# A change to a kernel

A Trainium2 kernel in raw Bass. Each change is traced through the code before it is run; then its result is given, and at the end why.

## The inputs

From the reference program:

~~~python
D_MODEL = 1024
BATCH = 1
SEQ = 512
DEPTH = 2
DEC_BATCH = 1
DEC_SEQ = 64
PAST_LEN = 128
CHUNK = 64
N_A = DEPTH // 2
N_B = DEPTH - N_A
RET_HEADS = 4
RET_DK = D_MODEL // RET_HEADS
RET_DV = 2 * RET_DK
RET_V = RET_HEADS * RET_DV
FOX_HEADS = 16
FOX_DH = D_MODEL // FOX_HEADS
FOX_W = FOX_HEADS * FOX_DH
D_FF = 2816
Q_BLOCK = 128
ROPE_BASE = 10000.0
EPS = 1e-6
kernel_name = "yoco_retention_fox_macaron_stream"
_drawn_inputs = setup_inputs
def setup_inputs(seed: int = 0) -> dict:
    key = jax.random.key(seed)
    ks = jax.random.split(key, 24)
    nrm = lambda k, shape, scale: jax.random.normal(k, shape, jnp.float32) * scale
    gain = lambda k, shape: 1.0 + 0.05 * jax.random.normal(k, shape, jnp.float32)
    return {
        'x_prompt': nrm(ks[0], (BATCH, SEQ, D_MODEL), 1.0),
        'x_sample': nrm(ks[1], (DEC_BATCH, DEC_SEQ, D_MODEL), 1.0),
        'state_ret': nrm(ks[2], (N_A, DEC_BATCH, RET_HEADS, RET_DK, RET_DV), 0.1),
        'cache_k': nrm(ks[3], (DEC_BATCH, PAST_LEN, FOX_HEADS, FOX_DH), 1.0),
        'cache_v': nrm(ks[4], (DEC_BATCH, PAST_LEN, FOX_HEADS, FOX_DH), 1.0),
        'cache_logf': jax.nn.log_sigmoid(3.0 + nrm(ks[5], (DEC_BATCH, PAST_LEN, FOX_HEADS), 1.0)),
        'ffn1_g': gain(ks[6], (DEPTH, D_MODEL)),
        'ffn1_w_in': nrm(ks[7], (DEPTH, D_MODEL, 2 * D_FF), D_MODEL ** -0.5),
        'ffn1_w_out': nrm(ks[8], (DEPTH, D_FF, D_MODEL), D_FF ** -0.5),
        'mix_g': gain(ks[9], (DEPTH, D_MODEL)),
        'ffn2_g': gain(ks[10], (DEPTH, D_MODEL)),
        'ffn2_w_in': nrm(ks[11], (DEPTH, D_MODEL, 2 * D_FF), D_MODEL ** -0.5),
        'ffn2_w_out': nrm(ks[12], (DEPTH, D_FF, D_MODEL), D_FF ** -0.5),
        'ret_w_in': nrm(ks[13], (N_A, D_MODEL, 2 * D_MODEL + 2 * RET_V), D_MODEL ** -0.5),
        'ret_gn_g': gain(ks[14], (N_A, RET_V)),
        'ret_w_out': nrm(ks[15], (N_A, RET_V, D_MODEL), RET_V ** -0.5),
        'kv_g': gain(ks[16], (D_MODEL,)),
        'fox_w_kvf': nrm(ks[17], (D_MODEL, 2 * FOX_W + FOX_HEADS), D_MODEL ** -0.5),
        'fox_b_f': jnp.linspace(1.0, 5.0, FOX_HEADS, dtype=jnp.float32) + nrm(ks[18], (FOX_HEADS,), 0.1),
        'fox_w_q': nrm(ks[19], (N_B, D_MODEL, FOX_W), D_MODEL ** -0.5),
        'fox_w_out': nrm(ks[20], (N_B, FOX_W, D_MODEL), FOX_W ** -0.5),
        'final_g': gain(ks[21], (D_MODEL,)),
    }
def setup_inputs(seed=0):
    import zlib
    import numpy as np
    out = dict(_drawn_inputs(seed))
    spreads = {}
    factors = {'state_ret': 6.378, 'cache_logf': 4.347}
    for name, (base, spread) in spreads.items():
        noise = np.random.default_rng([zlib.crc32(name.encode()), seed]).standard_normal(out[name].shape)
        drawn = base * np.exp(spread * noise) if base else spread * noise
        out[name] = __import__('jax').numpy.asarray(drawn.astype(out[name].dtype))
    for name, factor in factors.items():
        out[name] = (out[name] * factor).astype(out[name].dtype)
    return out
~~~

## The kernel

This version passes the check below. Parts that the changes do not touch are left out, as marked.

~~~python
from contextlib import ExitStack
import numpy as np
import concourse.bass as bass
from concourse import mybir
F32 = mybir.dt.float32
F32R = mybir.dt.float32r
BF16 = mybir.dt.bfloat16
I32 = mybir.dt.int32
ALU = mybir.AluOpType
ACT = mybir.ActivationFunctionType
AX_X = mybir.AxisListType.X
P = 128
D = 1024
KD = D // P
TP, TS = 512, 64
T = TP + TS
TA = T // 2
# ... lines 18 to 21 left out
FF_PARTS = [(0, 8), (8, 8), (16, 6)]
LAST = len(FF_PARTS) - 1
HEADS = 4
# ... lines 25 to 27 left out
PAIRS = FOX_HEADS // 2
EPS = 1e-6
# ... lines 30 to 36 stand in the diff
G11, DIF, S2, G12, S1, U22, S4 = range(7)
FACTORS = 7
ENTRY = [4, 5, 6, 0, 1, 2, 3]
RING = 7
BANK = [0, 2, 1, 0, 3, 2, 3]
SUMS = [S1, DIF, S2, S4]
# ... lines 43 to 49 left out
S_PLACE = ({3: (2, 0), 2: (3, 0), 0: (3, 384), 1: (6, 0)}, {3: (4, 0), 2: (5, 0), 0: (5, 384), 1: (7, 0)})
# ... lines 51 to 55 left out
PT_PLACE = (((2, 0), (3, 0), (6, 0)), ((4, 0), (5, 0), (6, 256)))
# ... lines 57 to 59 left out
S_BANK_RET = [5, 7, 4, 6, 5]
# ... lines 61 to 71 left out
C_QDEC = C_TRIS + TS
C_KDEC = C_QDEC + HEADS * TS
# ... lines 74 to 100 left out
def encoder(nc, A, O):
    sections, group0 = [], {}
    def ffn_sections(name):
        for part, (j0, n) in enumerate(FF_PARTS):
# ... lines 105 to 113 left out
    first, units_of, blocks, following, at = {}, {}, {}, {}, 0
    for n, (name, units, kt) in enumerate(sections):
        assert units % 4 == 0
        first[name], units_of[name], blocks[name] = at, units, kt
# ... lines 118 to 129 left out
    def done(g):
        return g - g // KF
    fhi_at = {}
    def comes(g, products):
        for i in products:
            fhi_at[g, i] = len(fhi_at) + 1
# ... lines 136 to 142 stand in the diff
            for a in more:
                comes(a, (G11, DIF))
            comes(g, (U22,))
            for a in more:
                comes(a, (S2,))
            comes(g, (S4,))
            for a in more:
                comes(a, (G12,))
    RET = first["ret"]
    RET_P = [RET, RET + 12, RET + 32, RET + 52]
    RET_O = [RET + 24, RET + 44, RET + 64, RET + 72]
# ... lines 154 to 165 left out
    with ExitStack() as ctx:
        def sem(name):
            return ctx.enter_context(nc.semaphore(name))
        base = nc.sbuf_base + (-nc.sbuf_base) % 64
        place = {"fixed": base}
        def sb(region, name, shape, dt=F32):
            size = int(np.prod(shape[1:])) * mybir.dt.size(dt)
            off = place[region]
            place[region] = off + size + (-size) % 32
            assert place[region] <= nc.sbuf_usable_end, (name, place[region])
            return nc.alloc_sbuf_tensor_at(name, list(shape), dt, offset=off)
# ... lines 177 to 190 left out
        dg = sb("fixed", "dg", [P, T])
        ssq = sb("fixed", "ssq", [P, T])
        sq = sb("fixed", "sq", [P, T])
# ... lines 194 to 207 left out
        acth = sb("ffn", "acth", [P, KD, T], F32R)
        actl = sb("ffn", "actl", [P, KD, T], F32R)
        place["tail"] = place["ffn"]
        u2, u4 = [sb("ffn", n, [P, 2, TA]) for n in ("u2", "u4")]
        place["entry"] = place["ffn"]
        gate = sb("ffn", "gate", [P, 2, T])
# ... lines 214 to 216 left out
        up = sb("ffn", "up", [P, 2, T])
        mix = sb("ffn", "mix", [P, 2, 3, TA])
        xmh = sb("ffn", "xmh", [P, QUADS, 3, TA], F32R)
        xml = sb("ffn", "xml", [P, QUADS, 3, TA], F32R)
        place["ret_last"] = place["ret"]
        rt = sb("ret", "rt", [P, 6, T])
        ogl2 = sb("ret_last", "ogl2", [P, 4, T], F32R)
        place["ret_last"] = place["ret"]
        qk = sb("ret", "qk", [P, 4, T])
# ... lines 226 to 232 stand in the diff
        sp_out = sb("ret_late", "sp_out", [P, 2, DV])
# ... lines 234 to 293 left out
        ps = ctx.enter_context(nc.psum_tensor("ps", [P, 8, 512], F32))
# ... lines 295 to 304 left out
        sums_ready = sem("sums_ready")
        fhi_ready = sem("fhi_ready")
        factor_ready = [sem(f"factor_ready_{n}") for n in names]
        made = [sem(f"made_{n}") for n in names]
        seeded1 = sem("seeded1")
# ... lines 310 to 317 left out
        up_ready = sem("up_ready")
# ... lines 319 to 325 left out
        taken = sem("taken")
# ... lines 327 to 335 left out
        xt_ready = sem("xt_ready")
# ... lines 337 to 346 stand in the diff
        diag_ready = sem("diag_ready")
# ... lines 348 to 350 left out
        gate_ready = sem("gate_ready")
# ... lines 352 to 465 left out
            return ps[:, :, :].rearrange("p b c -> p (b c)")[:, 1024 * (2 + j % 2):1024 * (2 + j % 2) + T]
# ... lines 467 to 472 stand in the diff
                g = closing.get(u - u % 4, None) if isinstance(u, int) else None
                if g is not None:
                    sp.wait_ge(factor_ready[U22 if u % 2 else G12], done(g - 2 + u % 4 // 2))
# ... lines 476 to 478 left out
            def load_pair(g, row, src):
                s = (2 * g + row) % RAW
                units = next((opening[a] for a in (g, g - 1) if a in opening), None)
                if units is None and (g - 2) % KF:
                    sp.wait_ge(factor_ready[U22 if row else G12], done(g - 2))
# ... lines 484 to 490 left out
            def ffn(w_in, w_out, name):
                w_in, w_out = tiles_of(w_in), tiles_of(w_out)
                for part, (j0, n) in enumerate(FF_PARTS):
                    g0, u1 = group0[name, part], first[f"{name}_out{part}"]
                    for i in range(n):
                        for row in range(2):
                            if g0 + i >= 2:
                                load_pair(g0 + i, row, w_in[j0 + i + KF * row])
                    for j in range(KD):
                        load(u1 + j, j, w_out[j][:, j0:j0 + n, :], n)
# ... lines 501 to 523 left out
            def ret_in_loads(u0, hd):
                tiles = [c0 + w * hd + c for c0, w in ((0, 2), (KD, 2), (2 * KD, 4), (4 * KD, 4)) for c in range(w)]
# ... lines 526 to 607 left out
        def factor_hi(act, g, i):
            first_of_all, units = g % KF == 1, opening.get(g - (g % KF == 1))
            if g > 1:
                act.wait_ge(made[i], done(g - 1))
            if units and (i < G12 or not first_of_all):
                act.wait_ge(unit_done, units - (KD - 1 if i < G12 else 1 if i < U22 else 0))
            if first_of_all and i >= G12:
                act.wait_ge(pair_done, 2 * (g // KF) + (1 if i < U22 else 2))
            if i in SUMS:
                act.wait_ge(sums_ready, sums_at(g, i))
            else:
                act.wait_ge(pair_in[(2 * g + (i == U22)) % RAW], 16 * (g // 2 + 1))
            nc.scalar.copy(entry(wh, i), source(g, i)).then_inc(fhi_ready, 1)
        def factor_lo(dve, g, i):
            dve.wait_ge(fhi_ready, fhi_at[g, i])
            nc.vector.tensor_tensor(entry(wl, i), source(g, i), entry(wh, i).bitcast(F32), ALU.subtract) \
                .then_inc(factor_ready[i], 1)
        def weight_sums(dve, g, which):
            a11, a12, a21, a22 = [quarter(g, row, col) for row in range(2) for col in range(2)]
            s1, s3, s2, s4 = [ws[:, n, :, :] for n in range(4)]
            for i in which:
                if i == S1:
                    dve.wait_ge(pair_in[(2 * g) % RAW], 16 * (g // 2 + 1))
                    dve.wait_ge(pair_in[(2 * g + 1) % RAW], 16 * (g // 2 + 1))
                if g > 1:
                    dve.wait_ge(factor_ready[i], done(g - 1))
                if i in (S2, S4):
                    dve.wait_ge(sums_ready, sums_at(g, i) - (2 if i == S2 else 1))
                out, in0, in1, op = {S1: (s1, a21, a22, ALU.add), DIF: (s3, a11, a21, ALU.subtract),
                                     S2: (s2, s1, a11, ALU.subtract), S4: (s4, a12, s2, ALU.subtract)}[i]
                nc.vector.tensor_tensor(out, in0, in1, op).then_inc(sums_ready, 1)
        def pair_hi(act, n, row):
            g, units = KF * n, opening[KF * n]
            if units:
                act.wait_ge(unit_done, units - 1 + row)
            act.wait_ge(pair_in[(2 * g + row) % RAW], 16 * (g // 2 + 1))
            nc.scalar.copy(slot(wh, row, KD), raw[:, (2 * g + row) % RAW, :, :]).then_inc(pair_hi_ready, 1)
        def pair_lo(dve, n, row):
            g = KF * n
            dve.wait_ge(pair_hi_ready, 2 * n + row + 1)
            nc.vector.tensor_tensor(slot(wl, row, KD), raw[:, (2 * g + row) % RAW, :, :], slot(wh, row, KD).bitcast(F32),
                                    ALU.subtract).then_inc(pair_lo_ready, 1)
# ... lines 650 to 684 left out
        def _(act):
            n_x = [0]
            def x_tile(j, gain):
# ... lines 688 to 693 stand in the diff
                return gains[:, first_gain(n) + j:first_gain(n) + j + 1]
            def x_plain(n, j):
                if n == 3 and j >= APART:
                    act.wait_ge(unit_done, first["fox_out"] + KD)
                nc.scalar.activation(xh[:, j, :], h[:, j, :], ACT.Copy, scale=gain_of(n, j)).then_inc(xfhi_ready, 1)
            def x_apart(n, q):
                act.wait_ge(pair_done, 2 * n + 2)
                act.wait_ge(mixed, mixed_at(n, "apart", q))
                nc.scalar.activation(xh[:, q, TA:T], apart_x[:, q % 2, :], ACT.Copy, scale=gain_of(n, q)).then_inc(xfhi_ready, 1)
            def x_scaled(n, q):
                if q >= 2:
                    act.wait_ge(mixed, mixed_at(n, "sums", q - 2))
                nc.scalar.activation(scaled_x[:, q % 2, :], h[:, q, TA:T], ACT.Copy, scale=gain_of(n, q)) \
                    .then_inc(scaled_ready, 1)
            def x_sums(n, q):
                act.wait_ge(mixed, mixed_at(n, "sums", q))
# ... lines 710 to 729 stand in the diff
                    def activated(g):
                        act.wait_ge(prod_ready, g + 1)
                        nc.scalar.copy(acth[:, g - g0, :], up[:, g % 2, :]).then_inc(act_hi, 1)
                    def gated(g):
                        act.wait_ge(gate_ready, g + 1)
                        nc.scalar.activation(gate[:, g % 2, :], gate[:, g % 2, :], ACT.Silu).then_inc(silu_ready, 1)
                    def bank(g, i):
                        return ps[:, 4 * (g % 2) + BANK[i], 0:TA]
                    def summed(g):
                        act.wait_ge(made[S1], done(g))
                        if done(g) > 2:
                            act.wait_ge(late_ready, done(g) - 2)
                        nc.scalar.copy(u4[:, g % 2, :], bank(g, S1)).then_inc(u4_ready, 1)
                    a0 = g0 + (part == 0)
                    for g in range(a0, g0 + n):
                        more = g < g0 + n - 1
# ... lines 746 to 755 stand in the diff
                        if g == g0 + 2 and part == 0 and entry is not None:
# ... lines 757 to 759 left out
                        factor_hi(act, g, U22)
                        act.wait_ge(made[S2], done(g))
                        if g >= 2:
                            act.wait_ge(up_ready, g - 1)
                        if g == a0 and part == 0:
                            act.wait_ge(rstd_ready, rstds[name])
                        nc.scalar.copy(bank(g, S1), bank(g, S2)).then_inc(seeded2, 1)
                        nc.scalar.copy(u2[:, g % 2, :], bank(g, S2)).then_inc(u2_ready, 1)
# ... lines 768 to 776 left out
                    split_hi(act, u1, u1 // 4, 0, n)
                    gated(g0 + n - 1)
                    activated(g0 + n - 1)
                    split_hi(act, u1 + 1, u1 // 4, 1, n)
                    def take_out(i, s):
# ... lines 782 to 787 stand in the diff
            def token_major(j):
                act.wait_ge(yt_done, j + 1)
                nc.scalar.copy(ytok[:, 0:4, P * j:P * j + P], ps[:, 4 + 2 * (j % 2), :].rearrange("p (i d) -> p i d", i=4)) \
                    .then_inc(ytok_ready, 1)
                nc.scalar.copy(ytok[0:TS, 4, P * j:P * j + P], ps[0:TS, 5 + 2 * (j % 2), 0:P]).then_inc(ytok_ready, 1)
# ... lines 793 to 799 left out
            nc.scalar.copy(gains[:, 0:G_MIX], ps[:, 0, 0:G_MIX]).then_inc(gains_ready, 1)
            act.wait_ge(gains_ready, 1)
            def turned(j):
                if j % 2 == 0:
                    act.wait_ge(xt_ready, j + 1)
                    nc.scalar.copy(h[:, j, :], x_slot(j)).then_inc(h0_act, 1)
# ... lines 806 to 836 left out
            def head(hd):
# ... lines 838 to 840 left out
                def values(t):
# ... lines 842 to 844 left out
                    at = C_KDEC + TT * hd + t
# ... lines 846 to 882 left out
                for c in range(2):
                    act.wait_ge(sp_done, 2 * hd + c + 1)
                    nc.scalar.copy(sp_out[:, c, :], ps[:, SP_BANK[c], :]).then_inc(sp_copied, 1)
# ... lines 886 to 889 left out
                for f in range(4):
# ... lines 891 to 893 left out
                    nc.scalar.copy((ogh if hd < HEADS - 1 else ogh2)[:, f, :], ogt[:, f, :]).then_inc(ogh_ready, 1)
            for hd in range(HEADS):
                head(hd)
            for n in range(KD):
                u = RET_O[HEADS - 1] + n
                if n < KD - 2:
# ... lines 900 to 912 stand in the diff
            def take_kv(n0):
                def take(i, s):
                    n = n0 + 4 * i + s
                    if n == 3:
                        act.wait_ge(fwp_ready, 2)
                        nc.scalar.copy(fwh[:, :, :], fwp[:, :, :]).then_inc(fwh_ready, 1)
# ... lines 919 to 970 left out
            def copy_third(t, e):
                bank, c0 = PT_PLACE[e][2]
# ... lines 973 to 1004 left out
            def take_fox(i, s):
                n = 4 * i + s
                act.wait_ge(taken, first["fox_out"] + n + 1)
                if n in (2, 3):
# ... lines 1009 to 1014 stand in the diff
                        x_scaled(3, n - QUADS + 2)
# ... lines 1016 to 1018 left out
            def first_row(eng, g, which):
                if which == 2:
                    pair_hi(eng, 3, 0)
# ... lines 1022 to 1033 left out
        def _(dve):
            n_x, n_norm, n_newton = [0], [0], [0]
            def x_tile(j, gain):
                n_x[0] += 1
                dve.wait_ge(xhi_ready, n_x[0])
                nc.vector.scalar_tensor_tensor(xl[:, j, :], h[:, j, :], gains[:, gain + j:gain + j + 1],
                                               xh[:, j, :].bitcast(F32), ALU.mult, ALU.subtract).then_inc(x_ready, 1)
            def gain_of(n, j):
                at = (G_FFN1, G_FFN2)[n % 2] + KD * (n // 2) + j
# ... lines 1043 to 1047 left out
            def x_apart(n, q):
                if q >= 2:
                    dve.wait_ge(xfactor_ready, x_at[n, "apart", q - 2])
                nc.vector.tensor_tensor(apart_x[:, q % 2, :], h[:, q, TA:T], h[:, q, 0:TA], ALU.subtract).then_inc(mixed, 1)
# ... lines 1052 to 1055 left out
            def x_mix(n, q):
                e, o, m = h[:, q, :], h[:, QUADS + q, :], mix[:, q % 2, :, :]
                dve.wait_ge(scaled_ready, QUADS * n + q + 1)
                if q >= 2:
                    dve.wait_ge(xfactor_ready, x_at[n, "sums", q - 2])
                nc.vector.scalar_tensor_tensor(m[:, 0, :], o[:, TA:T], gain_of(n, QUADS + q), scaled_x[:, q % 2, :],
                                               ALU.mult, ALU.subtract).then_inc(mixed, 1)
                dve.wait_ge(mixed, mixed_at(n, "sums", q) - 2)
                nc.vector.scalar_tensor_tensor(m[:, 1, :], e[:, 0:TA], gain_of(n, q), m[:, 0, :],
                                               ALU.mult, ALU.add).then_inc(mixed, 1)
                dve.wait_ge(mixed, mixed_at(n, "sums", q) - 1)
                nc.vector.scalar_tensor_tensor(m[:, 2, :], o[:, 0:TA], gain_of(n, QUADS + q), m[:, 1, :],
                                               ALU.mult, ALU.subtract).then_inc(mixed, 1)
            def x_sums(n, q):
                dve.wait_ge(xfhi_ready, x_at[n, "sums", q])
                nc.vector.tensor_tensor(xml[:, q, :, :], mix[:, q % 2, :, :], xmh[:, q, :, :].bitcast(F32),
                                        ALU.subtract).then_inc(xfactor_ready, 1)
# ... lines 1073 to 1102 left out
            def take_rstd_apart():
# ... lines 1104 to 1106 left out
                dve.wait_ge(rstd_ready, n_norm[0])
# ... lines 1108 to 1111 left out
            def take_scaled(u, s, j, gain, ring, held=up):
                dve.wait_ge(unit_done, u + 1)
                if n_scaled[0] >= 2:
                    dve.wait_ge(taken, u - 1)
                y = held[:, n_scaled[0] % 2, :]
                n_scaled[0] += 1
                nc.vector.scalar_tensor_tensor(y, unit_psum(s, ring), 0.5, rstd[:, :], ALU.mult, ALU.mult).then_inc(scaled, 1)
                dve.wait_ge(scaled, n_scaled[0])
                nc.vector.tensor_tensor(h[:, j, :], h[:, j, :], y, ALU.add).then_inc(taken, 1)
                if gain is not None:
                    x_tile(j, gain)
            def take_h(u, s, j, scale, gain, ring=2):
                dve.wait_ge(unit_done, u + 1)
                nc.vector.scalar_tensor_tensor(h[:, j, :], unit_psum(s, ring), scale, h[:, j, :],
# ... lines 1126 to 1131 stand in the diff
                if j == KD - 1:
                    nc.vector.tensor_tensor(sq7[:, :], h[:, j, :], h[:, j, :], ALU.mult).then_inc(sq7_ready, 1)
                if j >= 2:
                    dve.wait_ge(yt_done, j - 1)
                nc.vector.tensor_scalar(yT[:, j % 2, :], h[:, j, :], gains[:, G_FIN + j:G_FIN + j + 1], None, ALU.mult) \
# ... lines 1137 to 1156 stand in the diff
                x_apart(n, 0)
                x_apart(n, 1)
                for q in range(QUADS):
# ... lines 1160 to 1165 stand in the diff
                for part, (j0, n) in enumerate(FF_PARTS):
                    g0, u1 = group0[name, part], first[f"{name}_out{part}"]
                    def bank(g, i):
                        return ps[:, 4 * (g % 2) + BANK[i], 0:TA]
                    def late(g):
                        dve.wait_ge(made[DIF], done(g))
                        dve.wait_ge(u4_ready, done(g))
# ... lines 1173 to 1176 left out
                    def early(g):
                        dve.wait_ge(made[U22], done(g))
                        dve.wait_ge(u2_ready, done(g))
                        nc.vector.tensor_tensor(up[:, g % 2, 0:TA], bank(g, U22), u2[:, g % 2, :], ALU.add) \
                            .then_inc(up_ready, 1)
                    def gates(g):
                        dve.wait_ge(made[G12], done(g))
                        dve.wait_ge(made[S4], done(g))
# ... lines 1185 to 1198 left out
                    a0 = g0 + (part == 0)
# ... lines 1200 to 1229 left out
                    split_lo(dve, u1, None, 0, n)
                    early(g0 + n - 1)
                    gates(g0 + n - 1)
                    gated(g0 + n - 1)
# ... lines 1234 to 1243 stand in the diff
            nc.vector.memset(ssx[:, :], 1.0).then_inc(setup, 1)
# ... lines 1245 to 1258 left out
            dve.wait_ge(h0_act, QUADS)
# ... lines 1260 to 1265 left out
            def head(hd):
# ... lines 1267 to 1304 left out
                def keys(t):
# ... lines 1306 to 1310 left out
                    at = C_KDEC + TT * hd + t
# ... lines 1312 to 1326 left out
                def gated(f):
                    at = G_GN + 4 * hd + f
# ... lines 1329 to 1390 left out
                for c in range(2):
                    dve.wait_ge(sn_done, 2 * hd + c + 1)
                    nc.vector.scalar_tensor_tensor(s0[:, c, :], s0[:, c, :], const[:, C_GCH + hd:C_GCH + hd + 1],
                                                   ps[:, SN_BANK[c], :], ALU.mult, ALU.add).then_inc(sn_ready, 1)
# ... lines 1395 to 1411 left out
            for n in range(KD):
# ... lines 1413 to 1425 stand in the diff
            ffn("ffn2_0", G_KV)
# ... lines 1427 to 1517 left out
            def max_heads(t):
                dve.wait_ge(keys_in[t % 2], 16 * KEY_LOADS * (t // 2 + 1))
                for e, i in MAX_ORDER:
                    dve.wait_ge(qk_done, 7 * t + S_SCORED[e][i])
                    bank, c0 = S_PLACE[e][i]
# ... lines 1523 to 1574 left out
            prompt_lo(PAIRS - 1)
            sample_lo(PAIRS - 1)
# ... lines 1577 to 1587 stand in the diff
                        x_plain(3, j)
            def first_row(eng, g, which):
                if which == 2:
# ... lines 1591 to 1596 stand in the diff
            n_tail = [1]
            def tail(instruction):
# ... lines 1599 to 1602 left out
            nc.vector.tensor_scalar(tv[:, 0:4], ps[:, 0, 0:4], 1.0 / D, EPS, ALU.mult, ALU.add).then_inc(tail_step, 1)
# ... lines 1604 to 1606 left out
            for _ in range(3):
                tail(nc.vector.tensor_tensor(tn[:, :], ty[:, :], ty[:, :], ALU.mult))
                tail(nc.vector.scalar_tensor_tensor(tn[:, :], tn[:, :], -0.5, tv[:, :], ALU.mult, ALU.mult))
                tail(nc.vector.scalar_tensor_tensor(ty[:, :], tn[:, :], 1.5, ty[:, :], ALU.add, ALU.mult))
            assert n_tail[0] == TAIL_STEPS
            dve.wait_ge(ytok_ready, 2 * KD)
            for t in TAIL_DVE:
                o = ytok[0:ROWS[t], t, :]
# ... lines 1615 to 1649 stand in the diff
            def head_loads(hd):
                pool.dma_start(dm[:, :], A["decay_mask"][hd]).then_inc(head_in, 16)
                pool.dma_start(s0[:, :, :], state[hd]).then_inc(head_in, 16)
            def rope(hd, a):
                pool.wait_ge(taken, RET_P[hd] + 2 * a + 2)
# ... lines 1655 to 1659 left out
                nc.gpsimd.tensor_tensor(qk[:, 2 * a + 1, :], rt[:, 4, :], rt[:, 5, :], ALU.add).then_inc(rope_pool, 1)
                pool.wait_ge(rope_pool, 2 * hd + a + 1)
            def decayed_queries(hd):
# ... lines 1663 to 1665 left out
                for c in range(2):
                    at = C_QDEC + TS * hd
# ... lines 1668 to 1684 left out
            for hd in range(HEADS - 1):
                rope(hd + 1, 0)
                store_states(hd)
# ... lines 1688 to 1696 stand in the diff
            keys_out = kT_dram.rearrange("(t p) n -> t p n", p=P)
            for name, n0 in (("k", 0), ("v", KD)):
                out_p = O[f"{name}_prompt"][0].rearrange("(i p) (t e) d -> t p i (e d)", p=P, e=2)
                out_s = O[f"{name}_sample"][0].rearrange("n (t e) d -> t n (e d)", e=2)
                with pool.Fori(0, KD // 2) as i:
                    for b in range(2):
                        t = 2 * i + b
                        if name == "k":
                            apart(pool)
                            pool.wait_ge(taken, first["k"] + t + 1)
                            pool.dma_start(keys_out[t], kvt[:, b, :]).then_inc(kT_stored[b], 16)
                        apart(pool)
# ... lines 1709 to 1717 stand in the diff
                pool.wait_ge(kv_stored[n], 32 * KD)
            pool.wait_ge(f_stored, 32)
        @block.tensor
        def _(pe):
            def product(out, terms, start, stop):
                for n, (w, x) in enumerate(terms):
# ... lines 1724 to 1729 left out
            def unit(u, s, kt, mh, ml, before_block=None, ring=2, behind=None, release=None):
                pe.wait_ge(lo_ready, u + 1)
                behind = ring if behind is None else behind
                if not (isinstance(u, int) and u < behind):
                    pe.wait_ge(taken, u - behind + 1)
# ... lines 1735 to 1743 left out
            n_x, n_norm, n_act = [0], [1], [0]
            def x_arrives():
                n0 = n_x[0]
                n_x[0] += KD
# ... lines 1748 to 1754 stand in the diff
                mm.then_inc(msum_ready, 1)
            def spread_rstd(k, bank=4):
                if k == SPREAD_AT:
                    pe.wait_ge(diag_ready, TT * n_norm[0])
# ... lines 1759 to 1765 stand in the diff
            def factor_block(b, i, q):
                out = ps[:, 4 * b + BANK[i], 0:TA]
                e = 4 * ENTRY[i] + q
                begins = i in (G11, DIF)
# ... lines 1770 to 1774 left out
                if q == QUADS - 1:
                    mm.then_inc(made[i], 1)
            def block_product(n, g, b, i, arrives=False):
                pe.wait_ge(factor_ready[i], g - n)
                if not (isinstance(g, int) and g < 2):
                    if i == G11:
# ... lines 1781 to 1787 stand in the diff
                if i in (U22, S4):
                    pe.wait_ge(late_ready, g - n)
                for q in range(QUADS):
                    if arrives:
# ... lines 1792 to 1796 left out
            def plain_pair(n, units, norm, turn, midway):
                for row in range(2):
                    if units:
                        pe.wait_ge(taken, units if n == 2 and row else units - 1)
# ... lines 1801 to 1812 left out
            def factors(name, part, norm=False, turn=None, midway=None):
                n, g0, groups = FFNS.index(name), group0[name, part], FF_PARTS[part][1]
                units = opening[g0]
                if part == 0:
                    plain_pair(n, units, norm, turn, midway)
                    if name == "ffn1_1":
# ... lines 1819 to 1828 stand in the diff
                        block_product(n, g0, 0, i)
                    pe.wait_ge(taken, units)
# ... lines 1831 to 1836 left out
            def settled(name, part, u):
                g = group0[name, part] + FF_PARTS[part][1]
                if u < 4:
                    pe.wait_ge(gate_ready, g - 1 + u // 2)
                    pe.wait_ge(up_ready, g - 1 + u // 2)
# ... lines 1842 to 1846 left out
            def last_out(name, n0, n):
# ... lines 1848 to 1857 left out
                for j in range(KD):
                    settled("ffn2_1", LAST, 2 if j == 1 else j)
                    unit(u0 + j, j % 4, n, acth, actl, (lambda k: pe.wait_ge(act_ready, n0 + k + 1)) if j == 0 else None)
# ... lines 1861 to 1867 stand in the diff
                    nc.tensor.matmul(ps[0:r, 0, t:t + 1], ssq[:, P * t:P * t + r], ones[:, 0:1], start=True, stop=False)
# ... lines 1869 to 1871 left out
            def ffn(name, norm=True, arrives=None, midway=None):
                for part, (j0, n) in enumerate(FF_PARTS):
                    factors(name, part, norm and part == 0, arrives if part == 0 else None, midway if part == 0 else None)
                    n0 = n_act[0]
                    n_act[0] += n
                    if name == "ffn2_1" and part == LAST:
                        last_out(f"{name}_out{part}", n0, n)
                    else:
                        units(f"{name}_out{part}", acth, actl, lambda k: pe.wait_ge(act_ready, n0 + k + 1),
                              lambda j: settled(name, part, j))
# ... lines 1882 to 1904 left out
            def head(hd):
# ... lines 1906 to 1931 left out
                def scores(t):
                    bank = S_BANK_RET[t]
# ... lines 1934 to 2096 left out
            def scores(t):
# ... lines 2098 to 2104 left out
                for order, masks in zip(S_ORDER, MASK_ORDER):
                    for e, i in order:
                        r = slice(TS * e, TS * e + TS)
                        bank, c0 = S_PLACE[e][i]
                        nc.tensor.matmul(ps[:, bank, c0:c0 + KEYS[i]], qT[r, t % 4, P * i:P * i + P], kTp[r, b, 0:KEYS[i]],
                                         start=True, stop=False)
                    for e, i in masks:
                        bank, c0 = S_PLACE[e][i]
# ... lines 2113 to 2126 left out
            def turn_weights(t, e):
                pe.wait_ge(p_ready, 3 * t + e + 1)
                for n, blocks_n in enumerate(PT_BLOCKS):
                    bank, c0 = PT_PLACE[e][n]
# ... lines 2131 to 2227 left out
~~~

## The check

Each version is built for the chip and then run in the instruction-level simulator with its race detector on. The run must end, and the outputs must be finite and agree with the reference within bounds. A version can fail by a data race, a semaphore race, a deadlock, NaN or inf, wrong values, a read of memory that it has not written, or a refusal by the build. The simulator fills memory that was never written with NaN and refuses most reads of bytes that still belong to an earlier tile. The race detector takes semaphore waits and drains, with what follows from them, as order. Queue order serves between TensorE's matmuls and transposes, except in the row-tile case below; on another engine it does not order a compute instruction's write after an earlier compute instruction's read, whatever the distance. It also counts as data races, when nothing orders them, two engines on one PSUM bank and 32-partition quadrant, reads included; two matmuls from different row tiles of one tiling mode into one bank and quadrant; and two Pool instructions in which different Q7 cores both read or both write the same 16 partitions, the cores being counted from each operand's start partition. A wait on an engine's compute instruction covers its earlier compute instructions. Most reads of SBUF or PSUM bytes last written under another tensor's name are refused, padding included.

## Change 1, to the kernel above

~~~diff
--- before.py
+++ after.py
@@ -30,7 +30,6 @@
 RAW, SPLIT = 4, 2
 DEEP = 4
 SPREAD_AT = 6
-SQUARES_AT = 4
 TAIL_STEPS = 13
 FFNS = ("ffn1_0", "ffn2_0", "ffn1_1", "ffn2_1")
 QUADS = KD // 2
@@ -136,7 +135,7 @@
     for (name, part), g0 in group0.items():
         last = g0 + FF_PARTS[part][1] - 1
         a0 = g0 + (part == 0)
-        comes(a0, (G11, DIF, S2, G12, S1))
+        comes(a0, (G11, DIF, S2, G12, S1) if part else (G11, G12, S2, DIF, S1))
         for g in range(a0, last + 1):
             more = (g + 1,) if g < last else ()
             comes(g, (S1,) if g > a0 else ())
@@ -226,7 +225,6 @@
         ogh2 = sb("ret_last", "ogh2", [P, 4, T], F32R)
         place["ret_last"] = place["ret"]
         ogh = sb("ret", "ogh", [P, 4, T], F32R)
-        hsq = sb("ret_last", "hsq", [P, KD // 2, T])
         place["ret_late"] = place["ret_low"] = place["ret"]
         sT = sb("ret", "sT", [P, 1280 + TS])
         sTl = sb("ret_low", "sTl", [P, 1280 + TS], F32R)
@@ -337,10 +335,11 @@
         h0_act = sem("h0_act")
         h0_dve = sem("h0_dve")
         ssx_ready = sem("ssx_ready")
-        hsq_ready = sem("hsq_ready")
         xhi_ready = sem("xhi_ready")
         x_ready = sem("x_ready")
         sq_step = sem("sq_step")
+        squared = sem("squared")
+        sq_added = sem("sq_added")
         ssq_ready = sem("ssq_ready")
         msum_ready = sem("msum_ready")
         newton = sem("newton")
@@ -467,6 +466,12 @@
         def apart(eng):
             eng.wait_ge(setup, 1)
         rstds = {"ffn1_0": 1, "ffn2_0": 3, "ffn1_1": 4, "ffn2_1": 6}
+        def squares_in(norm, j):
+            return ssq if j == 0 else (sq, dg)[j % 2]
+        def squared_at(norm, j):
+            return KD * norm + j + 1
+        def added_at(norm, j):
+            return (KD - 1) * norm + j
         @block.sync
         def _(sp):
             def load(u, s, src, kt):
@@ -688,6 +693,12 @@
                 n_x[0] += 1
                 nc.scalar.activation(xh[:, j, :], h[:, j, :], ACT.Copy, scale=gains[:, gain + j:gain + j + 1]) \
                     .then_inc(xhi_ready, 1)
+            def square(norm, j):
+                if j == 0 and norm:
+                    act.wait_ge(msum_ready, norm)
+                if j >= 3:
+                    act.wait_ge(sq_added, added_at(norm, j - 2))
+                nc.scalar.activation(squares_in(norm, j)[:, :], h[:, j, :], ACT.Square).then_inc(squared, 1)
             def first_gain(n):
                 return (G_FFN1, G_FFN2)[n % 2] + KD * (n // 2)
             def gain_of(n, j):
@@ -710,20 +721,21 @@
                 nc.scalar.copy(xmh[:, q, :, :], mix[:, q % 2, :, :]).then_inc(xfhi_ready, 1)
             def enter(n, pairs):
                 g = KF * n + 1
+                factor_hi(act, g, G11)
                 for q in pairs:
                     x_sums(n, q)
                     if q + 2 < QUADS:
                         x_scaled(n, q + 2)
-                    if q == pairs[min(1, len(pairs) - 1)]:
-                        factor_hi(act, g, G11)
-                if not pairs:
-                    factor_hi(act, g, G11)
-                for i in (DIF, S2, G12, S1):
+                for i in (G12, S2, DIF, S1):
                     factor_hi(act, g, i)
-                for q in range(QUADS):
-                    x_apart(n, q)
                 act.wait_ge(pair_done, 2 * n + 2)
                 nc.scalar.copy(up[:, 0, :], pair_psum(2)).then_inc(up_ready, 1)
+                x_apart(n, 0)
+                x_apart(n, 1)
+                act.wait_ge(made[G11], done(g))
+                nc.scalar.copy(ps[:, 4 + BANK[S2], 0:TA], ps[:, 4 + BANK[G11], 0:TA]).then_inc(seeded1, 1)
+                x_apart(n, 2)
+                x_apart(n, 3)
             def ffn(name, gain, entry=None):
                 for part, (j0, n) in enumerate(FF_PARTS):
                     g0, u1 = group0[name, part], first[f"{name}_out{part}"]
@@ -746,10 +758,11 @@
                         if g > a0:
                             summed(g - 1)
                             factor_hi(act, g, S1)
-                        act.wait_ge(made[G11], done(g))
-                        if g >= 2:
-                            act.wait_ge(gate_ready, g - 1)
-                        nc.scalar.copy(bank(g, S2), bank(g, G11)).then_inc(seeded1, 1)
+                        if g > a0 or part:
+                            act.wait_ge(made[G11], done(g))
+                            if g >= 2:
+                                act.wait_ge(gate_ready, g - 1)
+                            nc.scalar.copy(bank(g, S2), bank(g, G11)).then_inc(seeded1, 1)
                         if more:
                             factor_hi(act, g + 1, G11)
                             factor_hi(act, g + 1, DIF)
@@ -782,6 +795,7 @@
                         if part == LAST and gain is not None:
                             act.wait_ge(taken, u1 + 4 * i + s + 1)
                             x_tile(4 * i + s, gain)
+                            square({"ffn1_0": 0, "ffn2_0": 2, "ffn1_1": 3}[name], 4 * i + s)
                         if part == LAST and gain is None and 4 * i + s >= 2:
                             token_major(4 * i + s - 2)
                     section(act, f"{name}_out{part}", split_hi, take_out, lead=lead_hi)
@@ -900,13 +914,12 @@
                     split_hi(act, u + 2, (u + 2) // 4, (u + 2) % 4, ret_blocks(u + 2))
                 if n == KD - 1:
                     pair_hi(act, 1, 0)
-                    pair_hi(act, 1, 1)
                 act.wait_ge(taken, RET_O[HEADS - 1] + n + 1)
                 x_plain(1, n)
-                if n >= KD // 2:
-                    nc.scalar.activation(hsq[:, n - KD // 2, :], h[:, n, :], ACT.Square).then_inc(hsq_ready, 1)
+                square(1, n)
                 if n in (2, 3):
                     x_scaled(1, n - 2)
+            pair_hi(act, 1, 1)
             enter(1, range(QUADS))
             act.wait_ge(sp_stored, 16 * HEADS)
             ffn("ffn2_0", G_KV)
@@ -1009,6 +1022,7 @@
                     x_scaled(3, n - 2)
                 if n < APART:
                     x_plain(3, n)
+                square(4, n)
                 if QUADS <= n < KD - 1:
                     x_sums(3, n - QUADS)
                     if n < APART:
@@ -1126,6 +1140,12 @@
                                                ALU.mult, ALU.add).then_inc(taken, 1)
                 if gain is not None:
                     x_tile(j, gain)
+            def add_square(norm, j):
+                dve.wait_ge(squared, squared_at(norm, j))
+                if j > 1:
+                    dve.wait_ge(sq_added, added_at(norm, j - 1))
+                add = nc.vector.tensor_tensor(ssq[:, :], ssq[:, :], squares_in(norm, j)[:, :], ALU.add)
+                add.then_inc(sq_added, 1)
             def take_last(u, j, s):
                 take_scaled(u, s, j, None, 2, y7)
                 dve.wait_ge(taken, u + 1)
@@ -1137,20 +1157,25 @@
                     .then_inc(y_ready, 1)
             def enter(n, pairs, roots=None):
                 g = KF * n + 1
-                for q in pairs[:2]:
+                for at, q in enumerate(pairs):
                     x_mix(n, q)
-                    x_sums(n, q)
-                weight_sums(dve, g, (S1, DIF, S2))
-                factor_lo(dve, g, G11)
-                for q in pairs[2:]:
-                    x_mix(n, q)
-                    x_sums(n, q)
-                factor_lo(dve, g, DIF)
+                    if at == 0:
+                        weight_sums(dve, g, (S1, DIF, S2))
+                    else:
+                        x_sums(n, q - 1)
+                    if at == 1:
+                        factor_lo(dve, g, G11)
+                if len(pairs) < 2:
+                    if not pairs:
+                        weight_sums(dve, g, (S1, DIF, S2))
+                    factor_lo(dve, g, G11)
                 if roots is not None:
                     roots()
+                if pairs:
+                    x_sums(n, pairs[-1])
+                factor_lo(dve, g, G12)
                 factor_lo(dve, g, S2)
-                weight_sums(dve, g, (S4,))
-                factor_lo(dve, g, G12)
+                factor_lo(dve, g, DIF)
                 if roots is not None:
                     take_rstd_apart()
                 factor_lo(dve, g, S1)
@@ -1160,6 +1185,7 @@
                     x_apart_lo(n, q)
                     if q + 2 < QUADS:
                         x_apart(n, q + 2)
+                weight_sums(dve, g, (S4,))
                 dve.wait_ge(pair_done, 2 * n + 1)
                 nc.vector.tensor_tensor(gate[:, 0, :], pair_psum(0), rstd[:, :], ALU.mult).then_inc(gate_ready, 1)
             def ffn(name, gain, entry=None):
@@ -1234,10 +1260,20 @@
                     activated(g0 + n - 1)
                     split_lo(dve, u1 + 1, None, 1, n)
                     def take_out(i, s):
+                        j = 4 * i + s
                         if part == LAST and gain is None:
-                            take_last(u1 + 4 * i + s, 4 * i + s, s)
-                        else:
-                            take_scaled(u1 + 4 * i + s, s, 4 * i + s, gain if part == LAST else None, DEEP)
+                            take_last(u1 + j, j, s)
+                            return
+                        take_scaled(u1 + j, s, j, None, DEEP)
+                        if part == LAST:
+                            norm = {"ffn1_0": 0, "ffn2_0": 2, "ffn1_1": 3}[name]
+                            if j:
+                                x_tile(j - 1, gain)
+                            if j > 1:
+                                add_square(norm, j - 1)
+                            if j == KD - 1:
+                                x_tile(j, gain)
+                                add_square(norm, j)
                     section(dve, f"{name}_out{part}", split_lo, take_out, lead=lead_lo)
             nc.vector.memset(ones[:, :], 1.0).then_inc(setup, 1)
             nc.vector.memset(nv[:, :], 1.0).then_inc(setup, 1)
@@ -1413,13 +1449,16 @@
                 u = RET_O[HEADS - 1] + n
                 if n < KD - 2:
                     split_lo(dve, u + 2, None, (u + 2) % 4, ret_blocks(u + 2))
-                take_h(u, n, n, 1.0, None, DEEP)
                 if n == KD - 1:
                     pair_lo(dve, 1, 0)
-                    pair_lo(dve, 1, 1)
+                take_h(u, n, n, 1.0, None, DEEP)
                 if n:
                     x_plain(1, n - 1)
+                if n > 1:
+                    add_square(1, n - 1)
             x_plain(1, KD - 1)
+            pair_lo(dve, 1, 1)
+            add_square(1, KD - 1)
             dve.wait_ge(sn_stored, 16 * HEADS)
             dve.wait_ge(unit_done, RET_O[HEADS - 1] + 1)
             enter(1, range(QUADS), lambda: token_rstd(6))
@@ -1577,11 +1616,14 @@
             def take_fox(i, s):
                 n = 4 * i + s
                 take_h(first["fox_out"] + n, s, n, 1.0, None, DEEP)
+                if n > 1:
+                    add_square(4, n - 1)
+                if QUADS <= n < KD - 1:
+                    dve.wait_ge(taken, first["fox_out"] + n + 1)
+                    x_mix(3, n - QUADS)
                 if n < APART:
                     x_plain(3, n)
                 if QUADS <= n < KD - 1:
-                    dve.wait_ge(taken, first["fox_out"] + n + 1)
-                    x_mix(3, n - QUADS)
                     x_sums(3, n - QUADS)
                 if n == KD - 1:
                     for j in range(APART, KD):
@@ -1591,6 +1633,7 @@
                     pair_lo(eng, 3, 0)
             section(dve, "fox_out", split_lo, take_fox, lead=first_row)
             pair_lo(dve, 3, 1)
+            add_square(4, KD - 1)
             nc.vector.memset(tv[:, :], 1.0).then_inc(tail_step, 1)
             enter(3, (3,), lambda: token_rstd(6))
             ffn("ffn2_1", None)
@@ -1615,35 +1658,22 @@
                 nc.vector.tensor_scalar(o, o, ty[0:ROWS[t], t:t + 1], None, ALU.mult).then_inc(y_dve, 1)
         @block.gpsimd
         def _(pool):
-            n_sq, n_norm = [0], [1]
-            def sum_squares(ready, tiles=KD, squared=KD):
-                if n_norm[0] > 1:
-                    pool.wait_ge(msum_ready, n_norm[0] - 1)
+            def sum_squares(ready, tiles):
+                pool.wait_ge(msum_ready, 5)
                 for j in range(tiles):
-                    square = sq[:, :]
-                    if j < squared:
-                        ready(j)
-                        out = sq if j else ssq
-                        nc.gpsimd.tensor_tensor(out[:, :], h[:, j, :], h[:, j, :], ALU.mult).then_inc(sq_step, 1)
-                        n_sq[0] += 1
-                        pool.wait_ge(sq_step, n_sq[0])
-                    else:
-                        pool.wait_ge(hsq_ready, j - squared + 1)
-                        square = hsq[:, j - squared, :]
+                    ready(j)
+                    out = sq if j else ssq
+                    nc.gpsimd.tensor_tensor(out[:, :], h[:, j, :], h[:, j, :], ALU.mult).then_inc(sq_step, 1)
+                    pool.wait_ge(sq_step, 2 * j if j else 1)
                     if j:
-                        add = nc.gpsimd.tensor_tensor(ssq[:, :], ssq[:, :], square, ALU.add)
+                        add = nc.gpsimd.tensor_tensor(ssq[:, :], ssq[:, :], sq[:, :], ALU.add)
                         if j < tiles - 1:
                             add.then_inc(sq_step, 1)
-                            n_sq[0] += 1
-                            pool.wait_ge(sq_step, n_sq[0])
+                            pool.wait_ge(sq_step, 2 * j + 1)
                         else:
                             add.then_inc(ssq_ready, 1)
-                            n_norm[0] += 1
             def h_taken(u0):
                 return lambda j: pool.wait_ge(taken, u0 + j + 1)
-            def ffn(name):
-                sum_squares(h_taken(first[f"{name}_out{LAST}"]), KD - 1 if name == "ffn2_1" else KD)
-            ffn("ffn1_0")
             state = A["state_ret"][0, 0].rearrange("h (c p) e -> h p c e", p=P)
             state_p = O["state_ret_prompt"][0, 0].rearrange("h (c p) e -> h p c e", p=P)
             state_s = O["state_ret_sample"][0, 0].rearrange("h (c p) e -> h p c e", p=P)
@@ -1688,9 +1718,6 @@
                 rope(hd + 1, 1)
                 decayed_queries(hd + 1)
             store_states(HEADS - 1)
-            pool.wait_ge(taken, RET_O[HEADS - 1] + SQUARES_AT + 1)
-            sum_squares(h_taken(RET_O[HEADS - 1]), squared=KD // 2)
-            ffn("ffn2_0")
             pool.wait_ge(unit_done, first["k"])
             pool.dma_start(fw[:, :, :], A["fox_w_kvf"][:, 2 * D:].rearrange("(k p) h -> p k h", p=P)).then_inc(fw_in, 16)
             pool.dma_start(clf[:, :], A["cache_logf"][0]).then_inc(fw_in, 16)
@@ -1709,9 +1736,7 @@
                         pool.wait_ge(kvtok_ready, 2 * (n0 + t) + 2)
                         pool.dma_start(out_p[t], kvtok[:, b, 0:4, :]).then_inc(kv_stored[b], 16)
                         pool.dma_start(out_s[t], kvtok[0:TS, b, 4, :]).then_inc(kv_stored[b], 16)
-            ffn("ffn1_1")
-            sum_squares(h_taken(first["fox_out"]))
-            ffn("ffn2_1")
+            sum_squares(h_taken(first[f"ffn2_1_out{LAST}"]), KD - 1)
             pool.wait_ge(sp_stored, 16 * HEADS)
             pool.wait_ge(sn_stored, 16 * HEADS)
             for n in range(2):
@@ -1748,7 +1773,7 @@
                 return lambda k: pe.wait_ge(x_ready, n0 + k + 1)
             def sum_partitions(bank=4):
                 n_norm[0] += 1
-                pe.wait_ge(ssq_ready, n_norm[0] - 1)
+                pe.wait_ge(sq_added, (KD - 1) * (n_norm[0] - 1))
                 for t in range(TT):
                     mm = nc.tensor.matmul(ps[0:ROWS[t], bank, t:t + 1], ssq[:, P * t:P * t + ROWS[t]], ones[:, 0:1],
                                           start=True, stop=True)
@@ -1759,7 +1784,8 @@
                     for a, z in CUTS:
                         mm = nc.tensor.matmul(pair_psum(bank)[:, a:z], ones[:, :], dg[:, a:z], start=True, stop=True)
                     mm.then_inc(spread, 1)
-            def spread_apart():
+            def spread_apart(g):
+                pe.wait_ge(up_ready, g + 1)
                 pe.wait_ge(diag_ready, TT * n_norm[0])
                 nc.tensor.matmul(ps[:, 2, 0:TS], ones[:, :], dg[:, TP:T], start=True, stop=True)
                 nc.tensor.matmul(ps[:, 7, :], ones[:, :], dg[:, 0:TP], start=True, stop=True).then_inc(spread, 1)
@@ -1781,7 +1807,7 @@
                         pe.wait_ge(gate_ready, g - 1)
                     if i == DIF:
                         pe.wait_ge(up_ready, g - 1)
-                if i == S2:
+                if i == S2 or i == G12 and arrives:
                     pe.wait_ge(seeded1, g - n)
                 if i == S1:
                     pe.wait_ge(seeded2, g - n)
@@ -1819,10 +1845,10 @@
                         pe.wait_ge(kvtok_ready, 4 * KD)
                     for bank in {"ffn1_0": (5,), "ffn1_1": (5, 7)}.get(name, ()):
                         nc.tensor.matmul(ps[:, bank, 0:TA], xh[:, 0, 0:P], xh[:, 0, 0:TA], start=True, stop=True)
-                    for i in (G11, DIF, S2, G12, S1):
+                    for i in (G11, G12, S2, DIF, S1):
                         block_product(n, g0 + 1, 1, i, True)
                         if i == G11 and norm:
-                            spread_apart()
+                            spread_apart(g0)
                 else:
                     pe.wait_ge(taken, units - 2)
                     for i in (G11, DIF, S2, G12, S1):
@@ -1861,7 +1887,7 @@
                     if j:
                         turn(j - 1)
                 pe.wait_ge(sq7_ready, 1)
-                pe.wait_ge(ssq_ready, n_norm[0])
+                pe.wait_ge(ssq_ready, 1)
                 pe.wait_ge(taken, u0 + KD)
                 for t in range(TT):
                     r = ROWS[t]
~~~

### Trace

1. The diff, hunk by hunk.
- `SQUARES_AT` goes. For part 0 the `fhi_at` order becomes G11, G12, S2, DIF, S1.
- Buffer `hsq` and semaphore `hsq_ready` go. Semaphores `squared` and `sq_added` come, with helpers that place the squares in `ssq`, `sq` and `dg`.
- ACT gains `square`. ACT `enter` is reordered, and the first `seeded1` copy (bank 4 to bank 5) moves into it.
- The ACT ret loop and `take_fox` call `square`; `pair_hi(act, 1, 1)` leaves the loop.
- DVE gains `add_square`. DVE `enter` is reordered: G12 lo comes early and the S4 weight sum comes last.
- The DVE ffn `take_out`, ret loop and `take_fox` call `add_square`; `x_tile` lags by one.
- Pool keeps one `sum_squares`, for the tail.
- PE waits on `sq_added` and `ssq_ready, 1`; `spread_apart` waits on `up_ready`; G12 waits on `seeded1`; block order is G11, G12, S2, DIF, S1.

2. Are the new counts consistent? `squared_at` is 8*norm+j+1. `added_at` is 7*norm+j. For norm 0 the adds j=1..7 leave `sq_added` at 7. `sum_partitions` raises `n_norm` from 1 to 2 and waits for 7*1 = 7. For norm 4 both sides give 35. In `take_out`, j=2 adds square 1, j=5 adds 4, and j=7 adds 6 and then 7, so all seven occur. The counts agree.

3. Is `ssq`, `sq` or `dg` overwritten early? `square` at j=3 writes `dg`, last holding j=1, after `added_at(norm, 1)`. At j=7 it waits for the add of 5. `square(norm, 0)` writes `ssq` after `msum_ready, norm`, which is PE's read of the previous norm. `square(norm, 1)` writes `dg` after a `taken` count from DVE. DVE's earlier work included taking rstd from the spread that read `dg`; the spread waits themselves are partly left out. DVE's own diagonal writes to `dg` follow the statistics from PE, which waited for the last add. `add_square` for j>1 waits for the previous add, which covers the same-engine read after write that the Trainium skill warns of on VectorE. These accesses are ordered as far as printed.

4. Do the moved loops lock up? ACT at ret n=5 waits for the add of square 3, issued by DVE in iteration 4. DVE at n=7 runs `pair_lo(dve, 1, 0)` before `take_h`; the matching `pair_hi` stands in ACT's n=7 trip before its wait on `taken`, and needs `units - 1` units done, which excludes the last. `pair_hi(act, 1, 1)` after the loop matches `pair_lo(dve, 1, 1)` after `x_plain(1, KD - 1)`. No cycle shows.

5. Pool's tail: `msum_ready, 5` means all five norms have been read from `ssq`. `sq_step` goes 1; 2, 3; 4, 5; and so on, and the waits are 1, 2*j, 2*j+1. j=6 raises `ssq_ready` to 1, as PE expects. This closes.

6. Does the new `enter` order fit the PE? ACT's order G11, G12, S2, DIF, S1 matches `comes`. ACT's G12 hi waits for `pair_done` 2n+1, which the plain pair supplies without help from S2. PE runs G11 and then `spread_apart`, which waits for `up_ready` g0+1, incremented by ACT after `pair_done` 2n+2. DVE takes rstd, then does `factor_lo` for S1, then `x_apart`. ACT's `x_apart` 0 and 1 come next and then `seeded1`, which frees G12. G12 shares bank 0 of its half with G11 (`BANK` 0), and the added wait `i == G12 and arrives` protects ACT's seed read. No cycle and no bank clash there.

7. `mix` uses two slots. `x_mix` of q=2 waits for the xfactor of sums 0, and `x_sums(n, 0)` is issued in the trip q=1. For `pairs = (3,)` the trip does `x_mix`, the weight sums, G11, the roots, and then `x_sums`. This is in order.

8. Does the moved `weight_sums(dve, g, (S4,))` still read live bytes? S4 is `a12 - s2`, where a12 is `quarter(g, 0, 1)`. S1's waits on `pair_in` for rows 0 and 1 show that the quarters lie in the loaded `raw` tiles. a12 belongs to row 0, slot (2g)%4.

9. Who refills that slot? `load_pair(g, row, src)` uses `s = (2 * g + row) % RAW` with RAW = 4, so group g+2 reuses group g's slots. Its printed guard is `sp.wait_ge(factor_ready[U22 if row else G12], done(g - 2))`. For ffn1_0 take g=3, row 0: s = 6%4 = 2. Group 1's row 0 is 2%4 = 2, the same slot. Neither 3 nor 2 is a part start, and (3-2)%22 = 1 is nonzero, so the wait is `factor_ready[G12] >= done(1) = 1`.

10. Before the change, DVE issued the S4 sum and then `factor_lo(dve, g, G12)`. A wait on G12 covered the earlier S4 read, so the refill was safe. Now DVE issues G12, S2, DIF, the rstd step, S1, the apart work, and only then S4. `factor_ready[G12]` reaches 1 well before S4 reads a12. SP may then start the DMA into slot 2 while DVE still has to read it.

11. Does another wait hold SP back? `load_pair(2, 1)` precedes it and uses slots of group 0 (s = 5%4 = 1), so it does not depend on group 1's S4. SP reaches g=3 row 0 before U22 of group 1 is needed. Lines 484 to 490 are left out; no printed line there adds an order on `sums_ready`. The same holds at g=25 against group 23 (22 counts, slot 50%4 = 2 = 46%4). On HWDGE a DMA runs independently of the compute queues, and here only a semaphore wait on SP would order the refill behind DVE's read.

12. Would the effect be wrong values first? If the DMA lands first, S4 takes group 3's a12, which is finite and wrong. The detector, however, reports the unordered write and read whichever comes first. S1, DIF and S2 are summed before G12, and U22 still guards row 1, so only S4 is exposed.

13. Weighing: the squares, semaphore counts and PE order hold. The S4 sum, moved behind the G12 factor whose semaphore frees its source slot, leaves a DMA write against a DVE read in SBUF with no order. It is met in the first feed-forward block. The forecast is a data race, subject only to the left-out lines of `load_pair`.

Verdict before the run: it fails with a data race (chance of passing: 12 in 100).

### Result

The version failed with a data race.

~~~text
RaceCondition: Single-core race (core 0)
READ(raw_52) without proper synchronization with prior op WRITE(raw_52) that updates pair_in2 to 32, but this READ only waited on pair_in2 >= 16. The prior op is SDMA packets on HWDGE queue of SP (qSPDynamicHW) engines 0,1,2,3,4,5,6,7,8,9,10,11,12,13,14,15 (#17 on engine 0).
Prior Instruction I-175 :  SP DMACopy wait:S[factor_ready_G12]>=1 out=[dt.float32@raw_52_set+2048:[[4096, 128], [128, 8], [1, 128]]] in=[dt.float32@in_ffn1_w_in_set+384:[[5632, 128], [720896, 8], [1, 128]]] queue=qSPDynamicHW mode=Copy oob_is_err=True cce_op=AluOpType.bypass single_packet=False ant_dge_precooked=True  update:S[pair_in2]+=16
Current Instruction I-5945 : DVE TensorTensor wait:S[sums_ready]>=3 out=[dt.float32@ws_55_set+1536:[[2048, 128], [1, 512]]] in=[dt.float32@raw_52_set+2560:[[4096, 128], [1, 512]], dt.float32@ws_55_set+1024:[[2048, 128], [1, 512]]] op=AluOpType.subtract  update:S[sums_ready]++1
~~~

## Trying a fix

Steps 8 to 10 found it: I-175 is SP's refill of `raw` after `factor_ready_G12` >= 1, and I-5945 is the DVE S4 sum reading a12 under `pair_in2`. The S4 sum must again precede `factor_lo(dve, g, G12)`, which needs no later refill.

~~~diff
--- before.py
+++ after.py
@@ -1174,4 +1174,5 @@
                 if pairs:
                     x_sums(n, pairs[-1])
+                weight_sums(dve, g, (S4,))
                 factor_lo(dve, g, G12)
                 factor_lo(dve, g, S2)
@@ -1186,5 +1187,4 @@
                     if q + 2 < QUADS:
                         x_apart(n, q + 2)
-                weight_sums(dve, g, (S4,))
                 dve.wait_ge(pair_done, 2 * n + 1)
                 nc.vector.tensor_tensor(gate[:, 0, :], pair_psum(0), rstd[:, :], ALU.mult).then_inc(gate_ready, 1)
~~~

The G12 increment now follows the S4 read on DVE, so SP's wait covers it in all four blocks. The S4 sum waits only for DVE's own S2 sum and, from n = 1, the previous group's S4 factor, so no cycle arises, and the four sums keep their order in `sums_ready`. The remaining risk is a second fault in left-out lines, such as the reuse of `dg` or the counts of `mixed`, which the early stop may have hidden. Chance of passing: 80 in 100.

The patched version passed the check.

The run confirms the order: with the S4 sum before the G12 factor, SP's wait covers the read of a12. The patch cures the fault with no wait added, though the patched version was not run on a chip. It gives up the late place of the S4 sum, so the G12 factor again stands behind it.

## Why change 1 failed

The rule: of the reads on the engine that raises a semaphore, a wait on it covers only those issued no later than the instruction that raises it; a later read needs some other order before the refill. It comes from the code and the checker's stated rule that a wait on an engine's compute instruction covers its earlier compute instructions. Before change 1 the S4 sum was issued just before the G12 factor, and that protected it. A chip would be exposed too: the Trainium skill has the issuing sequencer's wait as all that holds a DMA, so the tile can change before S4 reads. No run here shows wrong values.

The trace in hindsight. The forecast was right, and for the right cause. Steps 8 to 11 decided it, and they hold.

Step 3 left the statistics waits around `dg` open, and step 11 rested on left-out lines of `load_pair`. The message shows the DMA's wait and reports no order, which settles step 11 for group 3. The patched version differs from the failing one only in the place of the S4 sum. Under the check, then, the squares, the `sq_added` counts, Pool's tail, the moved `pair_hi` and `pair_lo` calls and the new PE order raised no fault. The later instance in step 11, group 25 against 23, was not reported, as the failing run stopped at the first race.

To carry over. When a change reorders reads of a ring slot on one engine, find which instruction's semaphore lets the loader refill that slot, and check that each read of the slot is still issued at or before it, or is ordered before the refill by another wait.
